# Attention stage: relative-bias band loaded straight to its final place, with key order reversed in the score columns, K transposes and V tiles

A Trainium2 kernel in raw Bass, reviewed for correctness before it was run.

## The reference

~~~python
import math
import jax
import jax.numpy as jnp
from jax import lax
import numpy as np
D_MODEL = 1024
BATCH = 1
SEQ = 256
DEPTH = 2
N_Q_HEADS = 16
N_KV_HEADS = 4
HEAD_DIM = D_MODEL // N_Q_HEADS
Q_PER_KV = N_Q_HEADS // N_KV_HEADS
WINDOW = 128
ATTN_BLOCK = 128
QKV_WIDTH = (N_Q_HEADS + 2 * N_KV_HEADS) * HEAD_DIM
N_BUCKETS = 32
MAX_DISTANCE = 128
SSM_EXPAND = 2
D_INNER = SSM_EXPAND * D_MODEL
SSM_HEAD_DIM = 64
N_SSM_HEADS = D_INNER // SSM_HEAD_DIM
N_SSM_GROUPS = 4
SSM_HEADS_PER_GROUP = N_SSM_HEADS // N_SSM_GROUPS
D_STATE = 128
CONV_WIDTH = 4
SSM_CHUNK = 128
D_XBC = D_INNER + 2 * N_SSM_GROUPS * D_STATE
D_IN_PROJ = D_INNER + D_XBC + N_SSM_HEADS
D_FF = 7 * D_MODEL // 2
N_EXPERTS = 8
TOP_K = 2
N_ATTN_LAYERS = (DEPTH + 1) // 2
N_SSM_LAYERS = DEPTH // 2
NORM_EPS = 1e-6
kernel_name = 'swa_sink_ssd_moe_hybrid'
def rms_norm(x, w, eps=NORM_EPS):
    xf = x.astype(jnp.float32)
    y = xf * lax.rsqrt(jnp.mean(xf * xf, axis=-1, keepdims=True) + eps)
    return (y * w.astype(jnp.float32)).astype(x.dtype)
def modulate(x, gain, shift, scale):
    return rms_norm(x, gain) * (1 + scale[:, None, :]) + shift[:, None, :]
def t5_causal_bucket(dist):
    max_exact = N_BUCKETS // 2
    d = jnp.maximum(dist, 0)
    df = jnp.maximum(d, 1).astype(jnp.float32)
    large = max_exact + (jnp.log(df / max_exact) / math.log(MAX_DISTANCE / max_exact)
                         * (N_BUCKETS - max_exact)).astype(jnp.int32)
    large = jnp.minimum(large, N_BUCKETS - 1)
    return jnp.where(d < max_exact, d, large)
def band_bias_and_mask(rel_bias, n_blocks):
    qi = jnp.arange(ATTN_BLOCK)[:, None]
    kj = jnp.arange(2 * ATTN_BLOCK)[None, :]
    dist = qi + ATTN_BLOCK - kj
    bias = rel_bias.astype(jnp.float32)[t5_causal_bucket(dist)]
    bias = jnp.transpose(bias, (2, 0, 1)).reshape(N_KV_HEADS, Q_PER_KV, ATTN_BLOCK, 2 * ATTN_BLOCK)
    key_pos = jnp.arange(n_blocks)[:, None, None] * ATTN_BLOCK - ATTN_BLOCK + kj[None]
    mask = (dist >= 0) & (dist < WINDOW) & (key_pos >= 0)
    return bias, mask
def swa_sink_attention(h, w_qkv, q_gain, k_gain, sinks, w_o, bias, mask):
    b, s, _ = h.shape
    nb = s // ATTN_BLOCK
    qkv = h @ w_qkv
    q, k, v = jnp.split(qkv, [N_Q_HEADS * HEAD_DIM, (N_Q_HEADS + N_KV_HEADS) * HEAD_DIM], axis=-1)
    q = rms_norm(q.reshape(b, s, N_Q_HEADS, HEAD_DIM), q_gain)
    k = rms_norm(k.reshape(b, s, N_KV_HEADS, HEAD_DIM), k_gain)
    v = v.reshape(b, s, N_KV_HEADS, HEAD_DIM)
    q = q.reshape(b, nb, ATTN_BLOCK, N_KV_HEADS, Q_PER_KV, HEAD_DIM)
    def band(t):
        t = t.reshape(b, nb, ATTN_BLOCK, N_KV_HEADS, HEAD_DIM)
        prev = jnp.pad(t, ((0, 0), (1, 0), (0, 0), (0, 0), (0, 0)))[:, :-1]
        return jnp.concatenate([prev, t], axis=2)
    kb, vb = band(k), band(v)
    scores = jnp.einsum('bnqhgd,bnkhd->bnhgqk', q, kb).astype(jnp.float32) * (HEAD_DIM ** -0.5) + bias
    scores = jnp.where(mask[None, :, None, None], scores, -jnp.inf)
    sink = sinks.astype(jnp.float32).reshape(1, 1, N_KV_HEADS, Q_PER_KV, 1, 1)
    m = jnp.maximum(jnp.max(scores, axis=-1, keepdims=True), sink)
    p = jnp.exp(scores - m)
    probs = p / (jnp.sum(p, axis=-1, keepdims=True) + jnp.exp(sink - m))
    out = jnp.einsum('bnhgqk,bnkhd->bnqhgd', probs.astype(vb.dtype), vb)
    return out.reshape(b, s, N_Q_HEADS * HEAD_DIM) @ w_o
def causal_depthwise_conv(u, w, bias):
    ch = u.shape[-1]
    y = lax.conv_general_dilated(u, w[:, None, :].astype(u.dtype), window_strides=(1,),
                                 padding=[(CONV_WIDTH - 1, 0)],
                                 dimension_numbers=('NWC', 'WIO', 'NWC'),
                                 feature_group_count=ch)
    return y + bias
def ssd_chunked_scan(x, dt, a, bmat, cmat):
    b, s = x.shape[:2]
    L = SSM_CHUNK
    nc = s // L
    G, HG = N_SSM_GROUPS, SSM_HEADS_PER_GROUP
    xd = (x * dt[..., None]).reshape(b, nc, L, G, HG, SSM_HEAD_DIM)
    a_cs = jnp.cumsum((dt * a).reshape(b, nc, L, G, HG), axis=2)
    bc = bmat.reshape(b, nc, L, G, D_STATE)
    cc = cmat.reshape(b, nc, L, G, D_STATE)
    causal = jnp.tril(jnp.ones((L, L), dtype=bool))
    a_t = jnp.moveaxis(a_cs, 2, -1)
    decay = jnp.exp(jnp.where(causal, a_t[..., :, None] - a_t[..., None, :], -jnp.inf))
    cb = jnp.einsum('bclgn,bcsgn->bcgls', cc, bc)
    y_diag = jnp.einsum('bcghls,bcsghp->bclghp', cb[:, :, :, None] * decay, xd)
    decay_to_end = jnp.exp(a_cs[:, :, -1:] - a_cs)
    states = jnp.einsum('bclgn,bclghp->bcghpn', bc, xd * decay_to_end[..., None])
    chunk_decay = jnp.exp(a_cs[:, :, -1])
    def step(hstate, inp):
        st, dec = inp
        return dec[..., None, None] * hstate + st, hstate
    h0 = jnp.zeros((b, G, HG, SSM_HEAD_DIM, D_STATE), states.dtype)
    _, prev = lax.scan(step, h0, (jnp.moveaxis(states, 1, 0), jnp.moveaxis(chunk_decay, 1, 0)))
    prev = jnp.moveaxis(prev, 0, 1)
    y_off = jnp.einsum('bclgn,bcghpn->bclghp', cc, prev) * jnp.exp(a_cs)[..., None]
    return (y_diag + y_off).reshape(b, s, N_SSM_HEADS, SSM_HEAD_DIM)
def mamba2_mixer(h, w_in, conv_w, conv_b, dt_bias, a_log, d_skip, norm_w, w_out):
    b, s, _ = h.shape
    f32 = jnp.float32
    zxbcdt = h @ w_in
    z, xbc, dt = jnp.split(zxbcdt, [D_INNER, D_INNER + D_XBC], axis=-1)
    xbc = jax.nn.silu(causal_depthwise_conv(xbc, conv_w, conv_b))
    xs, bmat, cmat = jnp.split(xbc, [D_INNER, D_INNER + N_SSM_GROUPS * D_STATE], axis=-1)
    xs = xs.reshape(b, s, N_SSM_HEADS, SSM_HEAD_DIM).astype(f32)
    bmat = bmat.reshape(b, s, N_SSM_GROUPS, D_STATE).astype(f32)
    cmat = cmat.reshape(b, s, N_SSM_GROUPS, D_STATE).astype(f32)
    dt = jax.nn.softplus((dt + dt_bias).astype(f32))
    a = -jnp.exp(a_log.astype(f32))
    y = ssd_chunked_scan(xs, dt, a, bmat, cmat) + d_skip.astype(f32)[:, None] * xs
    y = y.reshape(b, s, D_INNER).astype(h.dtype)
    y = rms_norm(y * jax.nn.silu(z), norm_w)
    return y @ w_out
def swiglu(h, w_gu, w_down):
    g, u = jnp.split(h @ w_gu, 2, axis=-1)
    return (jax.nn.silu(g) * u) @ w_down
def moe_swiglu(h, w_router, w_gu, w_down):
    logits = (h @ w_router).astype(jnp.float32)
    top_vals, top_idx = lax.top_k(logits, TOP_K)
    top_w = jax.nn.softmax(top_vals, axis=-1)
    combine = jnp.sum(jax.nn.one_hot(top_idx, N_EXPERTS, dtype=jnp.float32) * top_w[..., None], axis=-2)
    combine = combine.astype(h.dtype)
    out = jnp.zeros_like(h)
    for e in range(N_EXPERTS):
        out = out + combine[..., e:e + 1] * swiglu(h, w_gu[e], w_down[e])
    return out
def setup_inputs(seed: int = 0) -> dict:
    key = jax.random.key(seed)
    ks = jax.random.split(key, 24)
    f32 = jnp.float32
    nrm = lambda k, shape, sc: jax.random.normal(k, shape, f32) * sc
    na, nm = N_ATTN_LAYERS, N_SSM_LAYERS
    dt0 = jnp.exp(jax.random.uniform(ks[13], (nm, N_SSM_HEADS), f32)
                  * (math.log(0.1) - math.log(0.001)) + math.log(0.001))
    dt0 = jnp.maximum(dt0, 1e-4)
    return {
        'x': nrm(ks[0], (BATCH, SEQ, D_MODEL), 1.0),
        'c': nrm(ks[1], (BATCH, D_MODEL), 1.0),
        'ada_w': nrm(ks[2], (DEPTH, D_MODEL, 6 * D_MODEL), D_MODEL ** -0.5),
        'ada_b': nrm(ks[3], (DEPTH, 6 * D_MODEL), 0.02),
        'norm_gain': 1.0 + nrm(ks[4], (DEPTH, 2, D_MODEL), 0.1),
        'rel_bias': nrm(ks[5], (N_BUCKETS, N_Q_HEADS), 0.5),
        'attn_w_qkv': nrm(ks[6], (na, D_MODEL, QKV_WIDTH), D_MODEL ** -0.5),
        'attn_q_gain': 1.0 + nrm(ks[7], (na, HEAD_DIM), 0.1),
        'attn_k_gain': 1.0 + nrm(ks[8], (na, HEAD_DIM), 0.1),
        'attn_sinks': nrm(ks[9], (na, N_Q_HEADS), 0.5),
        'attn_w_o': nrm(ks[10], (na, N_Q_HEADS * HEAD_DIM, D_MODEL), (N_Q_HEADS * HEAD_DIM) ** -0.5),
        'ssm_w_in': nrm(ks[11], (nm, D_MODEL, D_IN_PROJ), D_MODEL ** -0.5),
        'ssm_conv_w': nrm(ks[12], (nm, CONV_WIDTH, D_XBC), CONV_WIDTH ** -0.5),
        'ssm_conv_b': nrm(ks[14], (nm, D_XBC), 0.02),
        'ssm_dt_bias': dt0 + jnp.log(-jnp.expm1(-dt0)),
        'ssm_a_log': jnp.log(jax.random.uniform(ks[15], (nm, N_SSM_HEADS), f32, 1.0, 16.0)),
        'ssm_d': 1.0 + nrm(ks[16], (nm, N_SSM_HEADS), 0.1),
        'ssm_norm_w': 1.0 + nrm(ks[17], (nm, D_INNER), 0.1),
        'ssm_w_out': nrm(ks[18], (nm, D_INNER, D_MODEL), D_INNER ** -0.5),
        'ffn_w_gu': nrm(ks[19], (na, D_MODEL, 2 * D_FF), D_MODEL ** -0.5),
        'ffn_w_down': nrm(ks[20], (na, D_FF, D_MODEL), D_FF ** -0.5),
        'moe_w_router': nrm(ks[21], (nm, D_MODEL, N_EXPERTS), D_MODEL ** -0.5),
        'moe_w_gu': nrm(ks[22], (nm, N_EXPERTS, D_MODEL, 2 * D_FF), D_MODEL ** -0.5),
        'moe_w_down': nrm(ks[23], (nm, N_EXPERTS, D_FF, D_MODEL), D_FF ** -0.5),
    }
def reference(x, c, ada_w, ada_b, norm_gain, rel_bias, attn_w_qkv, attn_q_gain, attn_k_gain,
              attn_sinks, attn_w_o, ssm_w_in, ssm_conv_w, ssm_conv_b, ssm_dt_bias, ssm_a_log,
              ssm_d, ssm_norm_w, ssm_w_out, ffn_w_gu, ffn_w_down, moe_w_router, moe_w_gu,
              moe_w_down):
    s = x.shape[1]
    bias, mask = band_bias_and_mask(rel_bias, s // ATTN_BLOCK)
    cond = jax.nn.silu(c)
    for i in range(DEPTH):
        j = i // 2
        mod = cond @ ada_w[i] + ada_b[i]
        sh1, sc1, g1, sh2, sc2, g2 = jnp.split(mod, 6, axis=-1)
        hm = modulate(x, norm_gain[i, 0], sh1, sc1)
        if i % 2 == 0:
            mix = swa_sink_attention(hm, attn_w_qkv[j], attn_q_gain[j], attn_k_gain[j],
                                     attn_sinks[j], attn_w_o[j], bias, mask)
        else:
            mix = mamba2_mixer(hm, ssm_w_in[j], ssm_conv_w[j], ssm_conv_b[j], ssm_dt_bias[j],
                               ssm_a_log[j], ssm_d[j], ssm_norm_w[j], ssm_w_out[j])
        x = x + g1[:, None, :] * mix
        hf = modulate(x, norm_gain[i, 1], sh2, sc2)
        if i % 2 == 0:
            ffn = swiglu(hf, ffn_w_gu[j], ffn_w_down[j])
        else:
            ffn = moe_swiglu(hf, moe_w_router[j], moe_w_gu[j], moe_w_down[j])
        x = x + g2[:, None, :] * ffn
    return x
_drawn_inputs = setup_inputs
def setup_inputs(seed=0):
    import zlib
    import numpy as np
    out = dict(_drawn_inputs(seed))
    spreads = {}
    factors = {'ssm_conv_b': 3.14, 'attn_sinks': 2.727}
    for name, (base, spread) in spreads.items():
        noise = np.random.default_rng([zlib.crc32(name.encode()), seed]).standard_normal(out[name].shape)
        drawn = base * np.exp(spread * noise) if base else spread * noise
        out[name] = jnp.asarray(drawn.astype(out[name].dtype))
    for name, factor in factors.items():
        out[name] = (out[name] * factor).astype(out[name].dtype)
    return out
~~~

## The kernel before

This version passed the check below.

Parts that the change does not touch are left out, as marked.

~~~python
import math
import numpy as np
import concourse.bass as bass
from concourse import mybir
P = 128
D = 1024
SEQ = 256
T = SEQ // P
KD = D // P
HEADS, KV, HD = 16, 4, 64
GQ = HEADS // KV
QKV = (HEADS + 2 * KV) * HD
WINDOW, BUCKETS, MAXDIST = 128, 32, 128
DI = 2 * D
SH, SHD, SG, NS = 32, 64, 4, 128
HG = SH // SG
XBC = DI + 2 * SG * NS
NPROJ = DI + XBC + SH
TAPS = 4
CH = XBC // P
FF = 7 * D // 2
EXPERTS = 8
EPS = 1e-6
MASKED = -1e30
HALF = 512
TW = 1024
RAW = 12
SPLIT = 4
FJ = FF // HALF
FK = FF // P
BODY = FJ * KD + FK
WARM_NORM, WARM_SSD, WARM_Y, WARM_MASK, WARM_ROUTE = 9, 5, 4, 2, 3
LEAD = 3
EARLY = {"qkv": 3, "wo": 4, "ffn": 2, "proj": 3, "wout": 4}
assert BODY % RAW == 0 and BODY % SPLIT == 0
IS_SCALE = (0, 1, 0, 0, 1, 0)
MOD_SLOT = ((0, 1, 2, 3, 4, 5), (0, 1, 2, 3, 4, 6))
def bucket_of(dist):
    exact = BUCKETS // 2
    if dist < exact:
        return dist
    return min(BUCKETS - 1, exact + int(math.log(dist / exact) / math.log(MAXDIST / exact) * (BUCKETS - exact)))
def shape_constants():
    i = np.arange(P)
    square = np.zeros((P, 6, P), np.float32)
    square[:, 5] = np.eye(P)[::-1]
    square[:, 0] = np.eye(P)
    square[:, 1] = 1
    square[:, 2] = i[:, None] <= i[None]
    square[:, 3] = i[:, None] < i[None]
    square[:, 4] = i[None]
    table = np.zeros((BUCKETS + 1, 3 * P), np.float32)
    for j in range(3 * P):
        dist = 2 * P - 1 - j
        table[bucket_of(dist) if 0 <= dist < WINDOW else BUCKETS, j] = 1
    return square.reshape(P, 6 * P), table
def build(nc, A, out, square_in, table_in, overflow_at=P):
    f32, f32r, i32, u32 = mybir.dt.float32, mybir.dt.float32r, mybir.dt.int32, mybir.dt.uint32
    ACT = mybir.ActivationFunctionType
    ALU = mybir.AluOpType
    AX = mybir.AxisListType
    top = [(nc.sbuf_base + 31) // 32 * 32]
    def place(name, shape, dtype=f32, at=None):
        size = int(np.prod(shape[1:])) * 4
        if at is None:
            at = top[0]
# ... lines 67 to 75 left out
    A_AT = area(2 * KD * SEQ * 4)
    U_AT = area(2 * FK * SEQ * 4)
    mod = place("mod", [P, 7, D])
    S_AT = area(2 * D * 4)
    square = place("square", [P, 5, P])
    F_AT = area(4096)
# ... lines 82 to 92 left out
    ident, ones, tri, tri_strict, column = (square[:, n, :] for n in range(5))
    rel_rows = place("rel_rows", [BUCKETS, HEADS], f32, A_AT + 512)
    vec_rows = place("vec_rows", [P, P], f32, A_AT)
    a_hi = place("a_hi", [P, KD, SEQ], f32r, A_AT)
    a_lo = place("a_lo", [P, KD, SEQ], f32r, A_AT + KD * SEQ * 4)
    ada = place("ada", [P, 2, D], f32, S_AT)
    hm = place("hm", [P, T, D], f32, S_AT)
    h_hi = place("h_hi", [P, FK, SEQ], f32r, U_AT)
    h_lo = place("h_lo", [P, FK, SEQ], f32r, U_AT + FK * SEQ * 4)
    h = place("h", [P, T, HALF], f32, F_AT)
    qkv = place("qkv", [P, T, QKV], f32, U_AT)
    bias = place("bias", [P, HEADS, 2 * P], f32, U_AT + 12288)
    bias_rev = [place(f"bias_rev{g}", [P, GQ, 2 * P], f32, at_)
                for g, at_ in enumerate((S_AT, S_AT + 4096, A_AT + 2048, A_AT + 10240))]
    reversal = mod[:, 6, 0:P]
    q_t = place("q_t", [P, KD, SEQ], f32, U_AT + 28672)
    k_t = place("k_t", [P, KV, SEQ], f32, U_AT + 36864)
    sc = place("sc", [P, 2, GQ * 2 * P], f32, U_AT + 40960)
    qk_square = place("qk_square", [P, T, HEADS * HD], f32, U_AT + 40960)
    p_t = [place("p_t0", [P, 1, GQ * P], f32, U_AT + 53248), place("p_t1", [P, 2, GQ * P], f32, U_AT + 49152)]
    k2 = place("k2", [P, T, KV, 2, HD], f32, U_AT + 53248)
    sinks = place("sinks", [P, HEADS], f32, F_AT)
    qk_gain = place("qk_gain", [P, 2, HD], f32, F_AT + 64)
    relb = place("relb", [BUCKETS + 1, HEADS], f32, F_AT + 576)
    table = place("table", [BUCKETS + 1, 3 * P], f32, F_AT + 640)
    reltab = place("reltab", [HEADS, 3 * P], f32, F_AT + 2176)
    NQK = HEADS + KV
# ... lines 120 to 148 left out
    EH = FK * P * 4
# ... lines 150 to 171 left out
    acc = [nc.alloc_psum_tensor(f"acc{n}", [P, 2 * HALF], f32) for n in range(3)]
    xb = [nc.alloc_psum_tensor(f"xb{n}", [P, HALF], f32) for n in range(2)]
    rel_dram = nc.dram_tensor("rel_scratch", (HEADS, 3 * P), f32, kind="Internal").ap()
# ... lines 175 to 210 left out
        sem(n) for n in ("t_hi_ready", "t_lo_ready", "tw_in", "tw_exp", "mask_ready", "route_ready"))
    pick_ready, yd_hi_ready, yd_lo_ready, final_step = (
        sem(n) for n in ("pick_ready", "yd_hi_ready", "yd_lo_ready", "final_step"))
    def ada_before(s):
        return min(n_ada, s * n_ada // (BODY - KD))
    def ada_after(s):
        return ada_before(s + 1) != ada_before(s)
    n_ada = 6 * KD
    raw0, spl0, pc0, pr0 = {}, {}, {}, {}
    at = [0, 0, 0, 0]
    for stage, raws, splits, pieces, pairs in (
        ("start", 0, 0, 2, 0), ("ada", 2 * KD, 2 * KD, 0, 2), ("norm0", 0, 0, 4, 0),
        ("qkv", 12, 12, 0, 4), ("heads", 0, 0, 6 + 2, 0), ("attend", 4 * KD, 0, 20 + 6, 12),
        ("wo", KD, KD, 0, 2), ("norm1", 0, 0, 4, 0),
        ("ffn", BODY + n_ada, BODY, 2 * FJ + 12, 2 * FJ + 2), ("norm2", 0, 0, 4, 0),
        ("proj", 5 * KD, 5 * KD, 2 + 22 + 1, 10),
        ("ssd", 0, 0, 8, 16), ("ynorm", 0, 0, 8, 0), ("wout", 2 * KD, 2 * KD, 0, 2),
        ("norm3", 0, 0, 4, 0), ("route", 0, 0, 3, 0), ("moe", 0, 0, 0, 0),
    ):
        raw0[stage], spl0[stage], pc0[stage], pr0[stage] = at
        at = [a + b for a, b in zip(at, (raws, splits, pieces, pairs))]
    def body_pieces(mixture):
        after = {}
        for j in range(FJ):
            after.setdefault(KD * (j + 1) + 3, []).extend(("h", j, t) for t in range(1 if mixture else T))
# ... lines 236 to 254 left out
    PIECES = {False: body_pieces(False), True: body_pieces(True)}
# ... lines 256 to 258 left out
        last = s == BODY - 1
        found = list(PIECES[mixture].get(s - LEAD, []))
        if last:
            for later in range(s - LEAD + 1, BODY):
                found += PIECES[mixture].get(later, [])
        return found
    UNITS = [(g, b) for g in range(KV) for b in range(T)]
    PER_UNIT = 4 * KD // len(UNITS)
    def score_pair(u):
        return pr0["attend"] + 3 * (u // 2) + u % 2
    def ada_pair(c):
        return pr0["ada"] + c if c < 2 else pr0["attend"] + 3 * (c - 2) + 2
    att_piece, out_piece, bias_piece, n = {}, {}, {0: pc0["heads"] + 2 * T}, pc0["attend"]
    for u, (g, b) in enumerate(UNITS):
        if u:
            out_piece[u - 1] = n
            n += 1
        att_piece[u] = n
        n += b + 1
        if u < KV - 1:
            bias_piece[u + 1] = n
            n += 2
    out_piece[len(UNITS) - 1] = n
    assert n + 1 == pc0["wo"]
    def turn_piece(t, part):
        return pc0["heads"] + (2 * T + 2 + t if part == 2 else 2 * t + part)
    SUNITS = [(c, g) for c in range(T) for g in range(SG)]
    ssd_pair, n = {}, pr0["ssd"]
    for what in [("a", 0), ("a", 1)] + [w for u in range(8) for w in ([("y", u)] + ([("a", u + 2)] if u < 6 else []))]:
        ssd_pair[what] = n
        n += 1
    def full_no(n):
        return len(UNITS) + n - pr0["ssd"] + 1
    PROJ_GROUPS = (2, 3, 4, 0, 1)
    NCV = CH // 2
    CBACK = 10
    def conv_in_at(q):
        return KD + 2 + 2 * q
    def conv_back_at(q):
        return conv_in_at(q) + 4
    DT_AT = 6
    DT_TURN_AT = KD + 3
    SUMS_AT = KD + 9
# ... lines 302 to 312 left out
    ROUND_PIECES = 4 + 16 * EXPERTS + 4
# ... lines 314 to 346 left out
    with block:
        @block.sync
        def _(sp):
            def load(no, src, e=0):
                if no >= RAW:
                    sp.wait_ge(raw_used, no - RAW + 1 + rep(e, BODY))
                dst = raw[:, no % RAW, :]
                if len(src.shape) == 3:
                    dst = dst.rearrange("p (h n) -> p h n", h=src.shape[1])
                sp.dma_start(dst, src).then_inc(raw_ready[no % RAW], 16)
            def row(src, n):
                return bass.AP(src.tensor, src.offset, [[0, P], [1, n]])
            sp.dma_start(square[:, :, :], square_in[:, 0:5 * P].rearrange("p (n m) -> p n m", n=5)).then_inc(ld_square, 16)
            sp.dma_start(reversal, square_in[:, 5 * P:6 * P]).then_inc(ld_square, 16)
            sp.dma_start(vec_rows[0:KD, :], A["c"].rearrange("b (k p) -> (b k) p", p=P)).then_inc(ld_vecs, 16)
            sp.dma_start(vec_rows[KD:KD + TAPS * CH, :], A["ssm_conv_w"][0].rearrange("t (k p) -> (t k) p", p=P)).then_inc(ld_vecs, 16)
# ... lines 363 to 367 left out
            sp.dma_start(w_r[:, :, :], A["moe_w_router"][0].rearrange("(k p) n -> p k n", p=P)).then_inc(ld_router, 16)
            sp.dma_start(sinks[:, :], row(A["attn_sinks"], HEADS)).then_inc(ld_att, 16)
            sp.dma_start(qk_gain[:, 0, :], row(A["attn_q_gain"], HD)).then_inc(ld_att, 16)
            sp.dma_start(qk_gain[:, 1, :], row(A["attn_k_gain"], HD)).then_inc(ld_att, 16)
            def ada_load(layer, no, i):
                c, k = divmod(i, KD)
                load(no, A["ada_w"][layer, k * P:(k + 1) * P, c * D:(c + 1) * D])
            no = 0
            for i in range(2 * KD):
                ada_load(0, no, i)
                no += 1
                if i == KD:
                    for half in range(2):
                        sp.dma_start(mod[:, 1 + 3 * half, :], row(A["norm_gain"][0, half:half + 1, :], D)).then_inc(ld_gain, 16)
                    sp.wait_ge(xb_done[1], 1)
                    sp.dma_start(rel_dram, reltab[:, :]).then_inc(st_rel, 16)
            w = A["attn_w_qkv"][0]
            for k in range(KD):
                load(no, w[k * P:(k + 1) * P, 0:D])
                no += 1
            for k in range(0, KD, 2):
                load(no, w[k * P:(k + 2) * P, D:QKV].rearrange("(h p) n -> p h n", h=2))
                no += 1
            def bias_load(g):
                sp.dma_start(bias_rev[g][:, :, :],
                             bass.AP(rel_dram.tensor, g * GQ * 3 * P, [[1, P], [3 * P, GQ], [1, 2 * P]])).then_inc(ld_bias[g // 2], 16)
            sp.wait_ge(st_rel, 16)
            sp.wait_ge(xb_full, pc0["qkv"])
            for g in (0, 1):
                bias_load(g)
            for i in range(2 * KD, 6 * KD):
                if i == 2 * KD + RAW:
                    sp.wait_ge(w_used, spl0["heads"])
                    for g in (2, 3):
                        bias_load(g)
                ada_load(0, no, i)
                no += 1
            for k in range(KD):
                load(no, A["attn_w_o"][0, k * P:(k + 1) * P, :])
                no += 1
            n = 0
            for s in range(BODY):
                load(no, swiglu_source(A["ffn_w_gu"][0], A["ffn_w_down"][0], s))
                no += 1
                if s == RAW:
                    sp.wait_ge(hm_ready, 4 * T)
                    for c in range(6):
# ... lines 415 to 430 left out
            sp.wait_ge(norm_free, 1)
            sp.dma_start(mod[:, 0:2, :], bass.AP(A["ssm_norm_w"].tensor, 0, [[0, P], [1, DI]])).then_inc(ld_norm, 16)
            for k in range(2 * KD):
                load(no, A["ssm_w_out"][0, k * P:(k + 1) * P, :])
# ... lines 435 to 450 left out
        def _(act):
# ... lines 452 to 456 left out
            def split_hi(no, w, e=0, per=0, per_raw=0):
                act.wait_ge(raw_ready[no % RAW], 16 * (no // RAW + 1) + rep(e, 16 * per_raw // RAW))
                if w >= SPLIT:
                    act.wait_ge(w_used, w - SPLIT + 1 + rep(e, per))
                act.activation(w_hi[:, w % SPLIT, :], raw[:, no % RAW, :], ACT.Copy).then_inc(hi_ready, 1)
            def early_hi(stage):
                for i in range(EARLY[stage]):
# ... lines 464 to 499 left out
            def norm(n, stage):
                if n:
                    norm_root(n)
                for hf in range(2):
                    for t in range(T):
                        b = piece(pc0[stage] + T * hf + t)
                        act.activation(a_hi[:, 4 * hf:4 * hf + 4, t * P:(t + 1) * P],
                                       b[:, :].rearrange("p (k m) -> p k m", k=4), ACT.Copy).then_inc(xb_hi, 1)
            b = piece(0)
            act.activation(vecs[:, :], b[:, 0:P], ACT.Copy).then_inc(xb_done[0], 1)
            act.wait_ge(xb_done[0], 1)
            act.activation(cond[:, :], vecs[:, 0:KD], ACT.Silu).then_inc(cond_ready, 1)
            act.wait_ge(cond_ready, 1)
            act.activation(cond_hi[:, :], cond[:, :], ACT.Copy).then_inc(cond_ready, 1)
            b = piece(1)
            act.activation(reltab[:, :], b[0:HEADS, 0:3 * P], ACT.Copy).then_inc(xb_done[1], 1)
            norm_root(0)
            def ada_hi(first, n):
# ... lines 518 to 522 left out
            def qkv_out(g, pr):
                lo, n = (0, D) if g == 0 else (D, QKV - D)
                for t in range(T):
                    act.activation(qkv[:, t, lo:lo + n], acc[(pr + t) % 3][:, 0:n], ACT.Copy).then_inc(acc_done[(pr + t) % 3], 1)
            QK_PARTS = ((slice(0, HEADS), slice(0, D)), (slice(HEADS, NQK), slice(D, NQK * HD)))
            def qk_squares(part):
                for n in range(pr0["qkv"] + T * part, pr0["qkv"] + T * (part + 1)):
                    act.wait_ge(acc_done[n % 3], n // 3 + 1)
                if part:
                    act.wait_ge(qk_ms, 1)
                cols = QK_PARTS[part][1]
                act.activation(qk_square[:, :, 0:cols.stop - cols.start], qkv[:, :, cols], ACT.Square).then_inc(qk_sq, 1)
            def qk_roots(part):
                act.wait_ge(qk_ms, part + 1)
                heads = QK_PARTS[part][0]
                act.activation(qk_ss[:, :, heads], qk_ss[:, :, heads], ACT.Sqrt).then_inc(qk_root, 1)
            def qk_steps(i):
                if i == KD + 1:
                    qk_squares(0)
                if i == KD + 2:
                    qk_roots(0)
            gemm("qkv", qkv_out, (KD, KD // 2), qk_steps)
            qk_squares(1)
            def bias_in(g):
                for m in range(2):
                    n, c = 2 * g + m, bias_piece[g] + m
                    b = piece(c)
                    act.activation(bias[:, 2 * n:2 * n + 2, :], b[:, :].rearrange("p (k m) -> p k m", k=2), ACT.Copy).then_inc(xb_done[c % 2], 1)
            def turns_out(t, part):
                c = turn_piece(t, part)
                b = piece(c)
                dst = k_t[:, :, t * P:(t + 1) * P] if part == 2 else q_t[:, 4 * part:4 * part + 4, t * P:(t + 1) * P]
                act.activation(dst, b[:, :].rearrange("p (k m) -> p k m", k=4), ACT.Copy).then_inc(xb_done[c % 2], 1)
            for n in range(2 * T):
                turns_out(n // 2, n % 2)
            qk_roots(1)
            warm(ACT.Exp)
            bias_in(0)
            for t in range(T):
                turns_out(t, 2)
            def exps(u):
                g, blk = UNITS[u]
                w = P * (blk + 1)
                act.wait_ge(max_ready, u + 1)
                for i in range(GQ):
                    act.activation(sc[:, u % 2, i * w:(i + 1) * w], sc[:, u % 2, i * w:(i + 1) * w], ACT.Exp,
                                   bias=stat[:, u % 2, 1, i:i + 1], accum_out=stat[:, u % 2, 2, i:i + 1])
                act.activation(stat[:, u % 2, 3, :], stat[:, u % 2, 3, :], ACT.Exp).then_inc(exp_ready, 1)
            def probs_out(u):
                g, blk = UNITS[u]
                for kc in range(blk + 1):
                    c = att_piece[u] + kc
                    b = piece(c)
                    act.activation(p_t[blk][:, kc, :], b[:, :], ACT.Copy).then_inc(xb_done[c % 2], 1)
            def heads_hi(u):
                g, blk = UNITS[u]
                b = piece(out_piece[u])
                act.activation(a_hi[:, 2 * g:2 * g + 2, blk * P:(blk + 1) * P],
                               b[:, 0:2 * P].rearrange("p (k m) -> p k m", k=2), ACT.Copy).then_inc(xb_hi, 1)
            exps(0)
            for u in range(8):
                if u:
                    heads_hi(u - 1)
                if u < 7:
                    exps(u + 1)
                probs_out(u)
                if u < KV - 1:
                    bias_in(u + 1)
            early_hi("wo")
            heads_hi(7)
            gemm("wo", None, (KD,))
            early_hi("ffn")
            norm(1, "norm1")
            def body(B):
                e = B.e
                for s in range(BODY):
                    if B.mixture or s >= EARLY["ffn"]:
                        split_hi(B.raw_no(s), B.spl + s, e, BODY, BODY)
                    if B.mixture and s == 2:
                        act.wait_ge(w_used, B.full(-1))
                        act.activation(yd_hi[:, :], acc[2][:, :], ACT.Copy).then_inc(yd_hi_ready, 1)
                    j, k = divmod(s, KD)
                    if 1 <= j <= FJ and k == 2:
                        act.wait_ge(w_used, B.full(j - 1))
                        for t in range(B.tiles):
                            act.activation(h[:, t, :], acc[B.pair(j - 1, t)[0]][:, 0:HALF], ACT.Silu).then_inc(gate_ready, 1)
                    for c, kind, *which in pieces_read_after(B.mixture, s):
                        c += B.pc
                        if kind == "h":
                            act.wait_ge(xb_full, c + 1 + rep(e, 16))
                            j, t = which
                            dst = (e_hi if B.mixture else h_hi)[:, 4 * j:4 * j + 4, t * P:(t + 1) * P]
                            act.activation(dst, xb[c % 2][:, :].rearrange("p (k m) -> p k m", k=4), ACT.Copy).then_inc(xb_hi, 1)
                        elif kind == "put":
                            act.wait_ge(xb_full, c + 1 + rep(e, 16))
                            act.activation(put[:, :, :], xb[c % 2][:, 0:T * P].rearrange("p (t m) -> p t m", t=T),
                                           ACT.Copy).then_inc(xb_done[c % 2], 1)
                        elif kind == "gather" and which[0] == 0:
                            act.wait_ge(xb_full, c + 1 + rep(e, 16))
                            q = which[1]
                            act.activation(g_hi[:, 4 * q:4 * q + 4, :], xb[c % 2][:, :].rearrange("p (k m) -> p k m", k=4),
                                           ACT.Copy).then_inc(xb_done[c % 2], 1)
            body(Body(False))
            early_hi("proj")
            norm(2, "norm2")
            def proj_out(gi, pr):
                g = PROJ_GROUPS[gi]
                for t in range(T):
                    n = pr + t
                    if g < 2:
                        act.activation(z_s[:, t, g * TW:(g + 1) * TW], acc[n % 3][:, :], ACT.Silu).then_inc(acc_done[n % 3], 1)
                    else:
                        act.activation(xbc[:, t, (g - 2) * TW:(g - 1) * TW], acc[n % 3][:, :], ACT.Copy).then_inc(acc_done[n % 3], 1)
            def rows_out(c, rows_, n):
                b = piece(c)
                act.activation(rows_[:, :], b[0:n, 0:SEQ], ACT.Copy).then_inc(xb_done[c % 2], 1)
            def mixer_steps(i):
                if i == DT_AT - 1:
                    act.wait_ge(ld_mix, 64)
                    act.activation(w_dt_hi[:, :, :], w_dt[:, :, :], ACT.Copy).then_inc(small_hi, 1)
                if i == DT_AT + LEAD:
                    rows_out(proj_piece["dt"], dt_rows, SH)
                if i == DT_TURN_AT + LEAD:
# ... lines 646 to 648 left out
                    own(act.activation(srow[:, 1, :], srow[:, 1, :], ACT.Exp))
                    act.activation(dt_e[:, :, :], dt_e[:, :, :], ACT.Ln, bias=ones[:, 0:1]).then_inc(dte_ready, 1)
                for q in range(NCV):
                    if q < CBACK and i == conv_back_at(q) + LEAD:
# ... lines 653 to 741 left out
        def _(dve):
# ... lines 743 to 841 left out
            def ada_row(c):
                n = ada_pair(c)
                if c < 2:
                    dve.wait_ge(w_used, spl0["ada"] + (c + 1) * KD)
                else:
                    dve.wait_ge(ada_ready, c - 1)
                dst = mod[:, MOD_SLOT[0][c], :]
                if IS_SCALE[c]:
                    dve.wait_ge(ld_gain, 32)
                    dve.scalar_tensor_tensor(dst, acc[n % 3][:, :], 1.0, dst, ALU.add, ALU.mult).then_inc(acc_done[n % 3], 1)
                else:
                    dve.tensor_copy(dst, acc[n % 3][:, :]).then_inc(acc_done[n % 3], 1)
            def ada_rows_stand(*groups):
                for c in groups:
                    n = ada_pair(c)
                    dve.wait_ge(acc_done[n % 3], n // 3 + 1)
            norm_root(0)
            for i in range(2 * KD):
# ... lines 860 to 866 left out
            qk_heads = qkv[:, :, 0:NQK * HD].rearrange("p t (h d) -> p t h d", d=HD)
            def qk_means(heads):
                n = heads.stop - heads.start
                own(dve.reduce_sum(qk_ss[:, :, heads], qk_square[:, :, 0:n * HD].rearrange("p t (h d) -> p t h d", d=HD), axis=AX.X))
                dve.tensor_scalar(qk_ss[:, :, heads], qk_ss[:, :, heads], 1.0 / HD, EPS, ALU.mult, ALU.add).then_inc(qk_ms, 1)
            def qk_scale(heads):
                n = heads.stop - heads.start
                own(dve.reciprocal(qk_ss[:, :, heads], qk_ss[:, :, heads]))
# ... lines 875 to 877 left out
            def qk_steps(i):
# ... lines 879 to 884 left out
                if i == KD + 3:
                    dve.wait_ge(ld_att, 48)
                    for t in range(T):
                        v = qk_heads[:, t, 0:HEADS, :]
                        dve.tensor_tensor(v, v, qk_gain[:, 0:1, :].to_broadcast([P, HEADS, HD]), ALU.mult).then_inc(qk_ready, 1)
            gemm("qkv", (KD, KD // 2), qk_steps)
            dve.wait_ge(qk_sq, 2)
# ... lines 892 to 894 left out
            for t in range(T):
                for twice in range(2):
                    dve.tensor_tensor(k2[:, t, :, twice, :], qk_heads[:, t, HEADS:NQK, :],
                                      qk_gain[:, 1:2, :].to_broadcast([P, KV, HD]), ALU.mult).then_inc(qk_ready, 1)
            def ada_beside(u, *halves):
                for m in halves:
                    if u >= 0:
                        c, k = divmod(PER_UNIT * u + m // 2, KD)
                        ada_half(raw0["attend"] + PER_UNIT * u + m // 2, k, c % 2, m % 2)
            def unit_scores(u, beside):
                g, blk = UNITS[u]
                w = P * (blk + 1)
                n = score_pair(u)
                if blk == 0:
                    for c in (bias_piece[g], bias_piece[g] + 1):
                        dve.wait_ge(xb_done[c % 2], c // 2 + 1)
                dve.wait_ge(acc_full, u + 1)
                s3 = sc[:, u % 2, 0:GQ * w].rearrange("p (i m) -> p i m", i=GQ)
                sink = sinks[:, GQ * g:GQ * (g + 1)].rearrange("p (i o) -> p o i", o=2)
                top_, exit_ = (stat[:, u % 2, q, :].rearrange("p (o i) -> p o i", o=2) for q in (0, 3))
                for o in range(2):
                    done = step(dve.scalar_tensor_tensor(s3[:, 2 * o:2 * o + 2, :],
                                                         acc[n % 3][:, o * HALF:o * HALF + 2 * w].rearrange("p (i m) -> p i m", i=2), HD ** -0.5,
                                                         bias[:, GQ * g + 2 * o:GQ * g + 2 * o + 2, (1 - blk) * P:2 * P], ALU.mult, ALU.add))
                ada_beside(beside, 0)
                dve.wait_ge(dve_step, done)
                dve.sem_inc(acc_done[n % 3], 1)
                done = step(dve.reduce_max(stat[:, u % 2, 0, :], s3, axis=AX.X))
                ada_beside(beside, 1)
                dve.wait_ge(dve_step, done)
                done = step(dve.tensor_tensor(top_, top_, sink, ALU.max))
                ada_beside(beside, 2)
                dve.wait_ge(dve_step, done)
                done = step(dve.tensor_scalar(stat[:, u % 2, 1, :], stat[:, u % 2, 0, :], -1.0, None, ALU.mult))
                dve.tensor_tensor(exit_, sink, top_, ALU.subtract).then_inc(max_ready, 1)
                return done
            def unit_probs(u):
# ... lines 932 to 941 left out
                dve.wait_ge(dve_step, done)
                dve.tensor_tensor(s3, s3, total.unsqueeze(2).to_broadcast([P, GQ, w]), ALU.mult).then_inc(p_ready, 1)
            def heads_lo(u):
                g, blk = UNITS[u]
# ... lines 946 to 952 left out
            for u in range(8):
                if u < 7:
                    if u:
                        dve.wait_ge(xb_full, att_piece[u - 1] + UNITS[u - 1][1] + 1)
                    unit_scores(u + 1, u)
                else:
# ... lines 959 to 1250 left out
        def _(pe):
# ... lines 1252 to 1328 left out
            pe.wait_ge(ld_tab, 32)
            pe.matmul(xb[1][0:HEADS, 0:3 * P], relb[:, :], table[:, :], start=True, stop=True).then_inc(xb_full, 1)
            pe.wait_ge(ld_rows, 16)
            def one_ada(c, n, pc):
                b = open_piece(pc)
                cols = slice(n * HALF, (n + 1) * HALF)
                if IS_SCALE[c]:
                    pe.matmul(b[:, :], ident[0:12, 6 + c:7 + c].to_broadcast([12, P]), bias_rows[:, cols], start=True, stop=False)
                pe.matmul(b[:, :], ones, ada[:, c % 2, cols], start=not IS_SCALE[c], stop=True).then_inc(xb_full, 1)
                if n == 1:
                    pe.wait_ge(xb_full, pc + 1)
                    pe.sem_inc(ada_ready, 1)
            HALVES = (slice(0, HALF), slice(HALF, 2 * HALF))
# ... lines 1342 to 1347 left out
            def ada_sum(c):
                ada_bias(c)
                pe.wait_ge(raw_used, raw0["attend"] + (c - 1) * KD)
                for cols in HALVES:
                    mm = pe.matmul(acc[ada_pair(c) % 3][:, cols], ones, ada[:, c % 2, cols], start=False, stop=True)
                mm.then_inc(ada_ready, 1)
            def ada_tiles():
                for i in range(2 * KD):
# ... lines 1356 to 1361 left out
                              for cols in HALVES]
                    for part in (cond_hi, cond_lo):
                        for o, hi, lo in halves:
                            pe.matmul(o, part[:, k:k + 1].to_broadcast([P, P]), hi, start=False, stop=False)
                    pe.wait_ge(raw_used, no + 1)
                    for o, hi, lo in halves:
                        mm = pe.matmul(o, cond_hi[:, k:k + 1].to_broadcast([P, P]), lo, start=False, stop=k == KD - 1)
                    mm.then_inc(w_used, 1)
            pe.wait_ge(cond_ready, 3)
            ada_tiles()
            norm(0, "norm0", pr0["qkv"])
            gemm("qkv", [[wide(k) for k in range(KD)], [[(k, 0, 0), (k + 1, 0, HALF)] for k in range(0, KD, 2)]], (a_hi, a_lo), rows_of="norm0")
            def bias_turn(g):
                if g == 2:
                    pe.wait_ge(ld_bias[1], 16 * 2)
                for m in range(2):
                    pe.matmul(open_piece(bias_piece[g] + m)[:, :], reversal,
                              bias_rev[g][:, 2 * m:2 * m + 2, :].rearrange("p k m -> p (k m)"),
                              start=True, stop=True).then_inc(xb_full, 1)
            for t in range(T):
                pe.wait_ge(qk_ready, t + 1)
                for part in range(2):
                    turn(turn_piece(t, part), lambda m: qkv[:, t, (4 * part + m) * P:(4 * part + m + 1) * P], 4)
            pe.wait_ge(ld_bias[0], 16 * 2)
            bias_turn(0)
            for t in range(T):
                pe.wait_ge(qk_ready, T + 2 * t + 2)
                turn(turn_piece(t, 2), lambda m: k2[:, t, m].rearrange("p a d -> p (a d)"), 4)
            for q in range(2):
                pe.wait_ge(xb_done[q], pieces_on(q, pc0["attend"]))
            def scores(u):
                g, blk = UNITS[u]
                w = P * (blk + 1)
                n = score_pair(u)
                o = open_pair(n % 3, n // 3)
                for i in range(GQ):
                    hh = HD * (i % 2)
                    at_ = HALF * (i % 2) + w * (i // 2)
                    mm = pe.matmul(o[:, at_:at_ + w], q_t[hh:hh + HD, (GQ * g + i) // 2, blk * P:(blk + 1) * P],
                                   k_t[hh:hh + HD, g, 0:w], start=True, stop=True)
                mm.then_inc(acc_full, 1)
            def turn_probs(u):
                g, blk = UNITS[u]
                w = P * (blk + 1)
                pe.wait_ge(p_ready, u + 1)
                for kc in range(blk + 1):
                    turn(att_piece[u] + kc, lambda m: sc[:, u % 2, m * w + kc * P:m * w + (kc + 1) * P], GQ)
            def attend(u):
                g, blk = UNITS[u]
                for kc in range(blk + 1):
                    c = att_piece[u] + kc
                    pe.wait_ge(xb_done[c % 2], c // 2 + 1)
                o = open_piece(out_piece[u])
                for odd in range(2):
                    for kc in range(blk + 1):
                        probs = p_t[blk][:, kc, 2 * P * odd:2 * P * (odd + 1)].rearrange("p (i m) -> p i m", i=2)
                        mm = pe.matmul(o[HD * odd:HD * (odd + 1), 0:2 * P].rearrange("p (i m) -> p i m", i=2),
                                       qkv[:, kc, D + KV * HD + g * HD:D + KV * HD + (g + 1) * HD], probs,
                                       start=kc == 0, stop=kc == blk)
                mm.then_inc(xb_full, 1)
            scores(0)
            scores(1)
            for u in range(8):
                if u:
                    attend(u - 1)
                if u < 6:
                    scores(u + 2)
                turn_probs(u)
                if u < KV - 1:
                    bias_turn(u + 1)
                if u and u % 2 == 0:
                    ada_sum(1 + u // 2)
            attend(7)
            ada_sum(5)
            for q in range(2):
                pe.wait_ge(xb_done[q], pieces_on(q, pc0["wo"]))
            gemm("wo", [[wide(k) for k in range(KD)]], (a_hi, a_lo))
            norm(1, "norm1", pr0["ffn"])
            def body(B):
                e = B.e
                per = 16 if B.mixture else 0
                gu = (g_hi, g_lo) if B.mixture else (a_hi, a_lo)
                hid = (e_hi, e_lo) if B.mixture else (h_hi, h_lo)
                for s in range(BODY):
# ... lines 1446 to 1469 left out
                    for c, kind, *which in PIECES[B.mixture].get(s, []):
                        c += B.pc
                        if kind == "h":
                            j, t = which
                            q, used = B.pair(j, t)
                            pe.wait_ge(acc_done[q], used + 1)
                            b = open_piece(c, e, per)
                            for m in range(4):
                                mm = pe.transpose(b[:, m * P:(m + 1) * P], h[:, t, m * P:(m + 1) * P], ident)
                            mm.then_inc(xb_full, 1)
                        elif kind == "ada":
                            cc, n = which
# ... lines 1482 to 1484 left out
                        elif kind == "scatter":
                            t, hf = which
                            pe.wait_ge(acc_done[2], B.pair(FJ, 0)[1] + 1)
                            scatter(c, t, hf, e, per)
                        elif kind == "put":
                            b = open_piece(c, e, per)
                            for t in range(T):
                                mm = pe.transpose(b[:, t * P:(t + 1) * P], r32(pick[:, t, :]), ident)
                            mm.then_inc(xb_full, 1)
                        elif kind == "gather":
                            gather(c, which[0], which[1], e, per, B.rnd)
# ... lines 1496 to 1644 left out
_INS = ["x", "c", "ada_w", "ada_b", "norm_gain", "rel_bias", "attn_w_qkv", "attn_q_gain", "attn_k_gain",
        "attn_sinks", "attn_w_o", "ssm_w_in", "ssm_conv_w", "ssm_conv_b", "ssm_dt_bias", "ssm_a_log",
        "ssm_d", "ssm_norm_w", "ssm_w_out", "ffn_w_gu", "ffn_w_down", "moe_w_router", "moe_w_gu", "moe_w_down"]
def kernel(**inputs):
# ... lines 1649 to 1654 left out
    A = {name: nc.dram_tensor(f"in_{name}", a.shape, f32, kind="ExternalInput").ap() for name, a in arrays.items()}
    out = nc.dram_tensor("out", (1, SEQ, D), f32, kind="ExternalOutput").ap()
# ... lines 1657 to 1660 left out
~~~

## The change

The old version loaded a mirrored bias band from `rel_dram` and turned it the right way up with matmuls against `reversal`, eight PSUM pieces in all. The new version mirrors the table, so that an overlapping-row DMA writes `bias` directly with the keys in descending order. K and V are reversed once instead: K inside its transposing matmul, and V in one extra piece. The score, probability and value indexing then follows the reversed key order, which removes the bias pieces, their staging buffers and their copies.

~~~diff
--- before.py
+++ after.py
@@ -50,9 +50,9 @@
     square[:, 3] = i[:, None] < i[None]
     square[:, 4] = i[None]
     table = np.zeros((BUCKETS + 1, 3 * P), np.float32)
     for j in range(3 * P):
-        dist = 2 * P - 1 - j
+        dist = j - (P - 1)
         table[bucket_of(dist) if 0 <= dist < WINDOW else BUCKETS, j] = 1
     return square.reshape(P, 6 * P), table
 def build(nc, A, out, square_in, table_in, overflow_at=P):
     f32, f32r, i32, u32 = mybir.dt.float32, mybir.dt.float32r, mybir.dt.int32, mybir.dt.uint32
@@ -101,10 +101,8 @@
     h_lo = place("h_lo", [P, FK, SEQ], f32r, U_AT + FK * SEQ * 4)
     h = place("h", [P, T, HALF], f32, F_AT)
     qkv = place("qkv", [P, T, QKV], f32, U_AT)
     bias = place("bias", [P, HEADS, 2 * P], f32, U_AT + 12288)
-    bias_rev = [place(f"bias_rev{g}", [P, GQ, 2 * P], f32, at_)
-                for g, at_ in enumerate((S_AT, S_AT + 4096, A_AT + 2048, A_AT + 10240))]
     reversal = mod[:, 6, 0:P]
     q_t = place("q_t", [P, KD, SEQ], f32, U_AT + 28672)
     k_t = place("k_t", [P, KV, SEQ], f32, U_AT + 36864)
     sc = place("sc", [P, 2, GQ * 2 * P], f32, U_AT + 40960)
@@ -219,9 +217,9 @@
     raw0, spl0, pc0, pr0 = {}, {}, {}, {}
     at = [0, 0, 0, 0]
     for stage, raws, splits, pieces, pairs in (
         ("start", 0, 0, 2, 0), ("ada", 2 * KD, 2 * KD, 0, 2), ("norm0", 0, 0, 4, 0),
-        ("qkv", 12, 12, 0, 4), ("heads", 0, 0, 6 + 2, 0), ("attend", 4 * KD, 0, 20 + 6, 12),
+        ("qkv", 12, 12, 0, 4), ("heads", 0, 0, 7, 0), ("attend", 4 * KD, 0, 20, 12),
         ("wo", KD, KD, 0, 2), ("norm1", 0, 0, 4, 0),
         ("ffn", BODY + n_ada, BODY, 2 * FJ + 12, 2 * FJ + 2), ("norm2", 0, 0, 4, 0),
         ("proj", 5 * KD, 5 * KD, 2 + 22 + 1, 10),
         ("ssd", 0, 0, 8, 16), ("ynorm", 0, 0, 8, 0), ("wout", 2 * KD, 2 * KD, 0, 2),
@@ -267,22 +265,20 @@
     def score_pair(u):
         return pr0["attend"] + 3 * (u // 2) + u % 2
     def ada_pair(c):
         return pr0["ada"] + c if c < 2 else pr0["attend"] + 3 * (c - 2) + 2
-    att_piece, out_piece, bias_piece, n = {}, {}, {0: pc0["heads"] + 2 * T}, pc0["attend"]
+    att_piece, out_piece, n = {}, {}, pc0["attend"]
     for u, (g, b) in enumerate(UNITS):
         if u:
             out_piece[u - 1] = n
             n += 1
         att_piece[u] = n
         n += b + 1
-        if u < KV - 1:
-            bias_piece[u + 1] = n
-            n += 2
     out_piece[len(UNITS) - 1] = n
     assert n + 1 == pc0["wo"]
     def turn_piece(t, part):
-        return pc0["heads"] + (2 * T + 2 + t if part == 2 else 2 * t + part)
+        return pc0["heads"] + (2 * T + 1 + t if part == 2 else 2 * t + part)
+    v_piece = pc0["heads"] + 2 * T
     SUNITS = [(c, g) for c in range(T) for g in range(SG)]
     ssd_pair, n = {}, pr0["ssd"]
     for what in [("a", 0), ("a", 1)] + [w for u in range(8) for w in ([("y", u)] + ([("a", u + 2)] if u < 6 else []))]:
         ssd_pair[what] = n
@@ -387,20 +383,14 @@
                 no += 1
             for k in range(0, KD, 2):
                 load(no, w[k * P:(k + 2) * P, D:QKV].rearrange("(h p) n -> p h n", h=2))
                 no += 1
-            def bias_load(g):
-                sp.dma_start(bias_rev[g][:, :, :],
-                             bass.AP(rel_dram.tensor, g * GQ * 3 * P, [[1, P], [3 * P, GQ], [1, 2 * P]])).then_inc(ld_bias[g // 2], 16)
             sp.wait_ge(st_rel, 16)
-            sp.wait_ge(xb_full, pc0["qkv"])
-            for g in (0, 1):
-                bias_load(g)
+            for half in range(2):
+                sp.dma_start(bias[:, half * HEADS // 2:(half + 1) * HEADS // 2, :],
+                             bass.AP(rel_dram.tensor, half * HEADS // 2 * 3 * P,
+                                     [[1, P], [3 * P, HEADS // 2], [1, 2 * P]])).then_inc(ld_bias[half], 16)
             for i in range(2 * KD, 6 * KD):
-                if i == 2 * KD + RAW:
-                    sp.wait_ge(w_used, spl0["heads"])
-                    for g in (2, 3):
-                        bias_load(g)
                 ada_load(0, no, i)
                 no += 1
             for k in range(KD):
                 load(no, A["attn_w_o"][0, k * P:(k + 1) * P, :])
@@ -542,23 +532,23 @@
                 if i == KD + 2:
                     qk_roots(0)
             gemm("qkv", qkv_out, (KD, KD // 2), qk_steps)
             qk_squares(1)
-            def bias_in(g):
-                for m in range(2):
-                    n, c = 2 * g + m, bias_piece[g] + m
-                    b = piece(c)
-                    act.activation(bias[:, 2 * n:2 * n + 2, :], b[:, :].rearrange("p (k m) -> p k m", k=2), ACT.Copy).then_inc(xb_done[c % 2], 1)
+            def values_out():
+                b = piece(v_piece)
+                act.activation(qkv[:, :, D + KV * HD:QKV], b[:, :].rearrange("p (t m) -> p t m", t=T), ACT.Copy).then_inc(xb_done[v_piece % 2], 1)
             def turns_out(t, part):
                 c = turn_piece(t, part)
                 b = piece(c)
-                dst = k_t[:, :, t * P:(t + 1) * P] if part == 2 else q_t[:, 4 * part:4 * part + 4, t * P:(t + 1) * P]
+                back = T - 1 - t
+                dst = k_t[:, :, back * P:(back + 1) * P] if part == 2 else q_t[:, 4 * part:4 * part + 4, t * P:(t + 1) * P]
                 act.activation(dst, b[:, :].rearrange("p (k m) -> p k m", k=4), ACT.Copy).then_inc(xb_done[c % 2], 1)
             for n in range(2 * T):
+                if n == T:
+                    qk_roots(1)
                 turns_out(n // 2, n % 2)
-            qk_roots(1)
             warm(ACT.Exp)
-            bias_in(0)
+            values_out()
             for t in range(T):
                 turns_out(t, 2)
             def exps(u):
                 g, blk = UNITS[u]
@@ -585,10 +575,8 @@
                     heads_hi(u - 1)
                 if u < 7:
                     exps(u + 1)
                 probs_out(u)
-                if u < KV - 1:
-                    bias_in(u + 1)
             early_hi("wo")
             heads_hi(7)
             gemm("wo", None, (KD,))
             early_hi("ffn")
@@ -904,19 +892,18 @@
             def unit_scores(u, beside):
                 g, blk = UNITS[u]
                 w = P * (blk + 1)
                 n = score_pair(u)
-                if blk == 0:
-                    for c in (bias_piece[g], bias_piece[g] + 1):
-                        dve.wait_ge(xb_done[c % 2], c // 2 + 1)
+                if u in (0, len(UNITS) // 2):
+                    dve.wait_ge(ld_bias[u * 2 // len(UNITS)], 16)
                 dve.wait_ge(acc_full, u + 1)
                 s3 = sc[:, u % 2, 0:GQ * w].rearrange("p (i m) -> p i m", i=GQ)
                 sink = sinks[:, GQ * g:GQ * (g + 1)].rearrange("p (i o) -> p o i", o=2)
                 top_, exit_ = (stat[:, u % 2, q, :].rearrange("p (o i) -> p o i", o=2) for q in (0, 3))
                 for o in range(2):
                     done = step(dve.scalar_tensor_tensor(s3[:, 2 * o:2 * o + 2, :],
                                                          acc[n % 3][:, o * HALF:o * HALF + 2 * w].rearrange("p (i m) -> p i m", i=2), HD ** -0.5,
-                                                         bias[:, GQ * g + 2 * o:GQ * g + 2 * o + 2, (1 - blk) * P:2 * P], ALU.mult, ALU.add))
+                                                         bias[:, GQ * g + 2 * o:GQ * g + 2 * o + 2, 0:w], ALU.mult, ALU.add))
                 ada_beside(beside, 0)
                 dve.wait_ge(dve_step, done)
                 dve.sem_inc(acc_done[n % 3], 1)
                 done = step(dve.reduce_max(stat[:, u % 2, 0, :], s3, axis=AX.X))
@@ -1370,24 +1357,24 @@
             pe.wait_ge(cond_ready, 3)
             ada_tiles()
             norm(0, "norm0", pr0["qkv"])
             gemm("qkv", [[wide(k) for k in range(KD)], [[(k, 0, 0), (k + 1, 0, HALF)] for k in range(0, KD, 2)]], (a_hi, a_lo), rows_of="norm0")
-            def bias_turn(g):
-                if g == 2:
-                    pe.wait_ge(ld_bias[1], 16 * 2)
-                for m in range(2):
-                    pe.matmul(open_piece(bias_piece[g] + m)[:, :], reversal,
-                              bias_rev[g][:, 2 * m:2 * m + 2, :].rearrange("p k m -> p (k m)"),
-                              start=True, stop=True).then_inc(xb_full, 1)
             for t in range(T):
                 pe.wait_ge(qk_ready, t + 1)
                 for part in range(2):
                     turn(turn_piece(t, part), lambda m: qkv[:, t, (4 * part + m) * P:(4 * part + m + 1) * P], 4)
-            pe.wait_ge(ld_bias[0], 16 * 2)
-            bias_turn(0)
+            for n in range(pr0["qkv"] + T, pr0["qkv"] + 2 * T):
+                pe.wait_ge(acc_done[n % 3], n // 3 + 1)
+            b = open_piece(v_piece)
+            for t in range(T):
+                mm = pe.matmul(b[:, t * KV * HD:(t + 1) * KV * HD], reversal, qkv[:, t, D + KV * HD:QKV], start=True, stop=True)
+            mm.then_inc(xb_full, 1)
             for t in range(T):
                 pe.wait_ge(qk_ready, T + 2 * t + 2)
-                turn(turn_piece(t, 2), lambda m: k2[:, t, m].rearrange("p a d -> p (a d)"), 4)
+                b = open_piece(turn_piece(t, 2))
+                for m in range(KV):
+                    mm = pe.matmul(b[:, m * P:(m + 1) * P], k2[:, t, m].rearrange("p a d -> p (a d)"), reversal, start=True, stop=True)
+                mm.then_inc(xb_full, 1)
             for q in range(2):
                 pe.wait_ge(xb_done[q], pieces_on(q, pc0["attend"]))
             def scores(u):
                 g, blk = UNITS[u]
@@ -1397,9 +1384,9 @@
                 for i in range(GQ):
                     hh = HD * (i % 2)
                     at_ = HALF * (i % 2) + w * (i // 2)
                     mm = pe.matmul(o[:, at_:at_ + w], q_t[hh:hh + HD, (GQ * g + i) // 2, blk * P:(blk + 1) * P],
-                                   k_t[hh:hh + HD, g, 0:w], start=True, stop=True)
+                                   k_t[hh:hh + HD, g, (T - 1 - blk) * P:T * P], start=True, stop=True)
                 mm.then_inc(acc_full, 1)
             def turn_probs(u):
                 g, blk = UNITS[u]
                 w = P * (blk + 1)
@@ -1415,9 +1402,9 @@
                 for odd in range(2):
                     for kc in range(blk + 1):
                         probs = p_t[blk][:, kc, 2 * P * odd:2 * P * (odd + 1)].rearrange("p (i m) -> p i m", i=2)
                         mm = pe.matmul(o[HD * odd:HD * (odd + 1), 0:2 * P].rearrange("p (i m) -> p i m", i=2),
-                                       qkv[:, kc, D + KV * HD + g * HD:D + KV * HD + (g + 1) * HD], probs,
+                                       qkv[:, blk - kc, D + KV * HD + g * HD:D + KV * HD + (g + 1) * HD], probs,
                                        start=kc == 0, stop=kc == blk)
                 mm.then_inc(xb_full, 1)
             scores(0)
             scores(1)
@@ -1426,10 +1413,8 @@
                     attend(u - 1)
                 if u < 6:
                     scores(u + 2)
                 turn_probs(u)
-                if u < KV - 1:
-                    bias_turn(u + 1)
                 if u and u % 2 == 0:
                     ada_sum(1 + u // 2)
             attend(7)
             ada_sum(5)
~~~

## The check

The check is the build for the chip, then a run in the instruction-level simulator with its race detector on. The run must end, and the outputs must be finite and agree with the reference within bounds. The ways it can end:

A. it passes
B. a data race: two accesses to the same memory (SBUF, PSUM or DRAM) that nothing orders, a PSUM bank conflict among them
C. a semaphore race: a wait that different increments can meet, or an increment or clear that is not ordered with a wait and can change what the wait sees
D. deadlock or hang: instructions wait on each other for ever, whether the build finds the cycle, the simulator stops, or the run times out
E. NaN or inf turns up in an output or on the way
F. wrong values: finite, but they differ from the reference by more than the check allows
G. a read of memory that was never written or still holds another tile's data, or an access out of bounds
H. the build refuses the kernel: no space, an operand or instruction that the hardware rules do not allow, or a check of the builder such as low-precision accumulation
I. the chip stops the program with an error

## The review, before the run

**Index algebra.** `reltab` column j now holds distance j-127. The DMA pattern `[[1, P], [3 * P, HEADS // 2], [1, 2 * P]]` gives `bias[q, m]` column q+m, so dist = q+m-127. Column m is therefore local key 127-m: the current block descending, then the previous block descending. The largest column read is 127+255 = 382, below 384.
- K: `matmul(k2, reversal)` yields column j = token 127-j. `back = T - 1 - t` puts tile 1 at columns 0–127 and tile 0 at 128–255, so column j is token 255-j.
- Scores: `(T - 1 - blk) * P:T * P` takes 128–255 for block 0 and 0–255 for block 1. This matches `bias[..., 0:w]`.
- V: `matmul(reversal, v)` reverses each tile. Probability chunk kc pairs with `qkv[:, blk - kc, ...]`: tiles 1 then 0 for block 1, and tile 0 for block 0.
- Head order in `bias` is still the row order of `rel_dram`. The second half starts at 8·384 = 3072, which is head 8.

**Piece counts.** "heads" is 4 + 1 + 2 = 7, numbered 6–12: q turns 6–9, `v_piece` 10, K turns 11 and 12. "attend" starts at 13 with 12 probability pieces and 8 output pieces. The last output is 32 and `pc0["wo"]` is 33, so the assert holds. PE and ACT walk the pieces in the same order. The pattern out, att, out / out, att, att, out already ran for units 4–7, where there were no bias pieces.

The total falls by 7, so parity flips for every later stage. The visible code indexes `c % 2` and `c // 2 + 1`. A piece opens only after the piece two before it is done, so increments on one `xb_done` stay ordered. The MoE body steps by 16 pieces, which leaves parity fixed over experts. `pieces_on(q, n)` takes the parity as an argument; its body is not shown.

**V in place.** PE reads V after waiting `acc_done` for pairs 4 and 5, which ACT increments after `qkv_out`. ACT's `values_out` overwrites V after `xb_full` reaches 11, which the last matmul raises. `attend` follows `pe.wait_ge(xb_done[q], pieces_on(q, pc0["attend"]))`. DVE touches only q and K columns, and `qk_squares` stops at column 1280.

**PSUM.** Two 256-column matmuls, or four of 128, each with `start=True`, share one bank on disjoint columns. A later start clears bits and not data (the Trainium skill, "PSUM — Partial Sum Buffer"), and nothing accumulates there. The fp32 permutation only adds zeros.

**Bias DMA.** It follows `st_rel` ≥ 16, so the DRAM write has landed. DVE waits `ld_bias[0]` at unit 0 and `ld_bias[1]` at unit 4. Each semaphore has a single 16 increment, and heads 0–7 and 8–15 match those halves. `bias` occupies U_AT+12288 to 28672, between `qkv` and `q_t`.

The load is no longer held behind norm0, so an unseen early scratch buffer there would race. The last QKV weight load (no = 27) waits for `raw_used` ≥ 16, which follows the first ada splits and, on DVE, `norm_root(0)`. The visible norm0 destinations are `hm` at S_AT and `a_hi`/`a_lo` at A_AT. Later `h_hi` writes follow the DVE reads of `bias`.

**Removed waits.** `bias_rev` no longer shares S_AT and A_AT, so the SP waits on `xb_full` and `w_used` have nothing left to protect. `ada` writes on DVE come after `acc_full` ≥ 2, hence after PE's reads of `hm`. Reuse of `sc` after `qk_square` is ordered by `qk_sq` and by DVE itself.

**`qk_roots(1)` moved between q turns.** It needs `qk_ms` ≥ 2. The DVE side of that needs `qk_squares(1)`, already issued on ACT, and none of the remaining turns. No cycle was found.

**`reversal`.** It lives in mod slot 6, loaded at the start and reused only by the second layer's rows. Its last read is now earlier than before.

**Least trusted:** the early DMA into U_AT+12288, together with the parity flip reaching code that is not shown.

Chances: A 86%, B 4%, C 1%, D 3%, E 1%, F 3%, G 1%, H 1%, I 0%.

Forecast: A

## The result

The version passed the check. It also gave the right result on a Trainium2 chip.

## Why

The version passed the check and gave the right result on the chip. Every slip below is an inference from the code and was not run.

**Key order.** The table line `dist = j - (P - 1)` and the DMA pattern `[[1, P], [3 * P, HEADS // 2], [1, 2 * P]]` give `bias[q, m]` the distance q + m - 127. Column m therefore means local key 127 - m, and columns from 128 up are the previous block, also descending.

Four other places follow the same order:
- `matmul(b[...], k2..., reversal)` makes column j of a K tile token 127 - j, and `back = T - 1 - t` puts the later tile first.
- The score slice `(T - 1 - blk) * P:T * P` takes columns 128–255 for block 0 and 0–255 for block 1.
- The bias slice `0:w` starts at local key 127 of the current block for both block cases.
- Probability chunk kc meets `qkv[:, blk - kc, ...]`, whose rows were reversed by the matmul against `reversal` and copied back by `values_out`.

The row maximum does not depend on key order, and the row sum depends on it through rounding at most. Had the V index stayed `kc`, block 0 would still be right and block 1 would pair each chunk with the wrong tile.

**V reversed in place.** ACT writes the V columns of `qkv` in `qkv_out`. PE reads them after waiting `acc_done` for pairs 4 and 5. The first `qk_ready` increments come from the q columns alone and do not order V; this wait does so directly. It may not be the only order: ACT's q turns follow `qk_squares(1)`, which waits for the same pairs, so if `open_piece` waits for the piece two before, as the review takes it to, piece 10 opens after ACT's copy in any case.

ACT's overwrite follows the piece's `xb_full`, which is raised by the last of the two matmuls. PE's reads in `attend` come after `pe.wait_ge(xb_done[q], pieces_on(q, pc0["attend"]))`, whose range includes piece 10.

**Piece numbers.** "heads" starts at 6 and holds 4 q turns, one V piece and two K turns, so "attend" starts at 13. DVE's wait `att_piece[u - 1] + UNITS[u - 1][1] + 1` at u = 1 is 14, the count once pieces 0 to 13 have been raised.

The assert `n + 1 == pc0["wo"]` tests only the 20 of "attend". Had "heads" stayed at 8, the assert would still hold, but that same wait would ask for 15, and at most 14 increments can come before `attend(0)`, since one number is never raised. ACT's wait for that probability piece, on whose copy `attend(0)` depends, would also ask for 15, so the stage would hang there at the latest.

**Bias load.** The SP engine waits `st_rel` ≥ 16, so the DRAM copy of `reltab` has landed. Each `ld_bias` semaphore now gets one increment of 16. DVE waits index `u * 2 // len(UNITS)`, which is 0 at unit 0 and 1 at unit 4. Unit 4 begins group 2, that is head 8, where the second half starts. Keeping the old `16 * 2` would wait for ever.

**Buffers.** `qkv` takes 12288 bytes from U_AT, `bias` the next 16384, and `q_t` starts at 28672, so the three do not meet. Dropping `bias_rev` removes its overlaps with S_AT and A_AT, which the deleted SP waits had guarded.

**Not settled by the printed code.** The early use of U_AT+12288 depends on placements left out, and the parity flip in later stages depends on code left out, the bodies of `open_piece` and `pieces_on` among it. Those places are covered by the passing run with the race detector, as far as that run executed them. How much time the change saves is not shown.

## On a chip

Here the chip run also gave the right result, so little is left open for these inputs. A simulator pass alone does not show how DMA completion times vary on silicon; that the `st_rel` and `ld_bias` waits cover this rests on the code and on the Trainium skill, "DMA: Bandwidth & Descriptors", which says that only the full count of 16 means all data has landed.

## The review in hindsight

The forecast was right. The deciding step was the index algebra: it fixed one meaning, "Column m is therefore local key 127-m", and then tested K, the scores, the bias slice and V against it for both blocks. The piece count with real numbers (6–12, then 13, ending at 32) closed the hang.

Two closures carry less than they may seem to. The review's "so the assert holds" is right, but that assert checks only the size of "attend" and would also hold with "heads" left at 8. What closes the point is the numbering 6–12 just before it.

"The fp32 permutation only adds zeros" gives no line or page showing that an fp32 value times one comes through unchanged. The passing comparison shows only that the result is within bounds.

The review named the early DMA into U_AT+12288 and the parity flip as least trusted, which fits what the printed lines leave open.

## What to carry to other kernels

When a change reverses or reorders an axis, write down what one column means as a formula and test every consumer against it, for each block case. An edge case such as block 0 can stay right while the general case is wrong. When pieces are removed from a numbered sequence, recount both the increments raised and each wait that is computed from the numbers, because an assert over one stage does not check the stage before it. When a buffer is transformed in place, find three orders: first write to read, read to overwrite, and overwrite to later reads.
